# A change to a kernel

A Trainium2 kernel in raw Bass. Each change is traced through the code before it is run; then its result is given, and at the end why.

## The inputs

From the reference program:

~~~python
D_MODEL = 2048
BATCH = 1
SEQ = 256
DEPTH = 2
DEC_BATCH = 8
DEC_SEQ = 8
PAST_LEN = 2048
PAGE_SIZE = 128
N_META = 16
N_EVEN = (DEPTH + 1) // 2
N_ODD = DEPTH // 2
D_A = D_MODEL // 2
H_A = 8
BS_A = D_A // H_A
CONV_A = 4
C_RG = 8.0
D_B = D_MODEL // 2
H_B = 8
DK_B = D_B // H_B
DV_B = D_B // H_B
CHUNK_B = 64
LB_FLOOR = 1e-30
D_C = D_MODEL // 2
GROUP_C = 16
G_C = D_C // GROUP_C
P_C = 64
D_FF = ((8 * D_MODEL // 3 + 127) // 128) * 128
CONV_F = 3
EPS = 1e-6
EVEN_SPLITS = (D_A, D_A, D_B, D_B, D_B, D_B)
EVEN_SPLIT_IDX = tuple(int(v) for v in np.cumsum(EVEN_SPLITS)[:-1])
kernel_name = "hybrid_rglru_hgrn2_s5_convffn_step"
F32 = jnp.float32
~~~

The reference program's inputs, by name, type and shape:

~~~text
x_prompt: float32 [1, 256, 2048]
x_sample: float32 [8, 8, 2048]
state_a_conv: float32 [1, 8, 3, 1024]
state_a_h: float32 [1, 8, 1024]
state_b_S: float32 [1, 8, 8, 128, 128]
state_c_re: float32 [1, 8, 64, 64]
state_c_im: float32 [1, 8, 64, 64]
state_ffn_conv: float32 [2, 8, 2, 5504]
meta_tokens: float32 [16, 2048]
g_mix: float32 [2, 2048]
w_in_e: float32 [1, 2048, 6144]
conv_a_w: float32 [1, 4, 1024]
conv_a_b: float32 [1, 1024]
w_ra: float32 [1, 8, 128, 128]
b_ra: float32 [1, 8, 128]
w_ia: float32 [1, 8, 128, 128]
b_ia: float32 [1, 8, 128]
lam_a: float32 [1, 1024]
lb_logits: float32 [1, 1024]
gn_b: float32 [1, 1024]
w_out_e: float32 [1, 2048, 2048]
w_in_c: float32 [1, 2048, 1024]
lam_re: float32 [1, 64, 64]
lam_im: float32 [1, 64, 64]
log_dt: float32 [1, 64]
bmat_re: float32 [1, 64, 64, 16]
bmat_im: float32 [1, 64, 64, 16]
cmat_re: float32 [1, 64, 16, 64]
cmat_im: float32 [1, 64, 16, 64]
d_skip: float32 [1, 1024]
w_glu_v: float32 [1, 1024, 2048]
w_glu_g: float32 [1, 1024, 2048]
g_ffn: float32 [2, 2048]
w_up: float32 [2, 2048, 5504]
w_gate: float32 [2, 2048, 5504]
conv_f_w: float32 [2, 3, 5504]
conv_f_b: float32 [2, 5504]
w_down: float32 [2, 5504, 2048]
g_final: float32 [2048]
~~~

## The kernel

This version passes the check below. Parts that the changes do not touch are left out, as marked.

~~~python
import numpy as np
import concourse.bass as bass
from concourse import mybir
from contextlib import ExitStack
F32 = mybir.dt.float32
F32R = mybir.dt.float32r
U32 = mybir.dt.uint32
ALU = mybir.AluOpType
ACT = mybir.ActivationFunctionType
ds = bass.ds
P = 128
D = 2048
DC = D // P
META, SEQ = 16, 256
TP = META + SEQ
NS, LS = 8, 8
T = TP + NS * LS
DA = D // 2
HEADS = DA // P
FFC = 43
# ... lines 21 to 27 left out
G5, C5, P5 = 64, 16, 64
PAIRS = G5 // 2
CH = 16
STEP = 4
BLK = 1 + CH + NS
XW = STEP * BLK
QUARTER = PAIRS // 4
DEAD = META - 2
PCH = TP // CH
LEVELS = (0, 1, 2, 4, 8, 16, 32, 64, 128, 256)
NLV = len(LEVELS)
LVR, LVT = 16, NLV + 1
LV_HALF = {5: 1, 6: 2, 7: 4, 8: 5, 9: 7, 10: 8}
LV_END = {4: 0, 6: 3, 8: 6, 10: 9}
DECAYS = {2: (0, 168), 4: (168, 84), 8: (252, 42), 16: (294, 17), 32: (311, 8), 64: (319, 4), 128: (323, 2)}
POOL_HEAD, DVE_HEAD = 9, 12
CREDIT = 4
# ... lines 45 to 52 stand in the diff
for _name, _w in (("g_mix", 32), ("g_ffn", 32), ("g_final", 16),
                  ("conv_f_w", 258), ("conv_f_b", 86),
                  ("conv_a_w", 32), ("conv_a_b", 8), ("b_ra", 8), ("b_ia", 8), ("lam_a", 8), ("lb", 8),
                  ("gn_b", 8), ("d_skip", 8), ("a_h", 64), ("a_conv", 192)):
    COL[_name] = _n
# ... lines 58 to 61 left out
        self.eng, self.sem, self.base, self.k, self.i, self.per = eng, sem, 0, 0, None, 0
    def then(self, ins):
        ins.then_inc(self.sem, 1)
        self.k += 1
        if self.i is None:
            self.eng.wait_ge(self.sem, self.base + self.k)
        else:
            self.eng.wait_ge(self.sem, self.i * self.per + (self.base + self.k))
# ... lines 70 to 78 left out
    def enter(self, i, per, first=0):
# ... lines 80 to 85 left out
class Phase:
# ... lines 87 to 93 left out
    def group(self, i, r):
        return i * self.groups + (self.group0 + r)
# ... lines 96 to 123 left out
def build(nc, a, o):
    PH, _ = plan()
    ctx = ExitStack()
    with ctx:
        def sb(name, shape, dt=F32):
            return ctx.enter_context(nc.sbuf_tensor(name, shape, dt))
        def sem(name):
            return ctx.enter_context(nc.semaphore(name))
# ... lines 132 to 136 left out
        ident = sb("ident", [P, P])
        ones = sb("ones", [P, P])
        masks = sb("masks", [P, 4])
        rs = sb("rs", [P, T])
        ssq = sb("ssq", [P, T])
        sq = sb("sq", [P, T])
# ... lines 143 to 148 left out
        def place(name, shape, at, dt=F32):
# ... lines 150 to 153 left out
        act, at_h = place("act", [P, 16, 2, T], 0, F32R)
        h, at_u = place("h", [P, DC, 2, T], at_h, F32R)
        def union(at, *items):
            out = []
            for name, shape in items:
                t, at = place(name, shape, at)
                out.append(t)
            return out
        xin, rows = union(at_u, ("xin", [P, 3, D]), ("rows", [P, 9, P]))
        (XA, CT, IG, AA, HH, GA, Q, FZ, V, GB, SB, K, FM, QF, W, OB, TK, TV, TVM, WR, SS, SR, FE, FT, AT, AX, EM, M4, SEL, OT) = union(
# ... lines 164 to 166 left out
            ("TVM", [P, NS // 2, P]), ("WR", [P, 2, P]), ("SS", [P, NS, P]), ("SR", [P, P]), ("FE", [P, NS]),
            ("FT", [P, 368]), ("AT", [P, T]), ("AX", [P, P + 2 * CH]), ("EM", [P, 339]), ("M4", [P, NS // 2]), ("SEL", [P, 4 * LS]), ("OT", [P, 2, P]))
        slot_bytes = 2 * T * 4
        sqj, tsq, tss, DG = union(0, ("sqj", [P, 3, 4, D // 4]), ("tsq", [P, 3, 4]), ("tss", [P, 4]), ("DG", [P, 3, P]))
        XC, RT = union(14 * slot_bytes, ("XC", [P, T]), ("RT", [P, T]))
        UPW = 2 + TP + NS * (2 + LS)
# ... lines 173 to 187 stand in the diff
        sq5, = union(at_u + 4 * 8 * STEP * XW, ("sq5", [P, 2, QUARTER, 3, CH]))
        bp, bq = union(at_u + 4 * 8 * STEP * XW, ("bp", [P, PAIRS, C5]), ("bq", [P, PAIRS, C5]))
        A64 = ncva.rearrange("p s r c -> p (s r c)")[:, 0:3 * PAIRS].rearrange("p (k q) -> p k q", k=3)
        at_f = at_u + 18080
        CT1, CT2, C0, B2, AP5, eye5 = union(
            at_f, ("CT1", [P, 8, 2, P]), ("CT2", [P, 8, 2, P]), ("C0", [P, 2, PAIRS, C5]), ("B2", [P, 2, PAIRS, C5]),
            ("AP5", [P, 3, len(POWERS), PAIRS]), ("eye5", [P, C5]))
        C4, = union(at_f + 4 * (16 * P * 2 + 2 * PAIRS * C5), ("C4", [P, 2, PAIRS, C5]))
# ... lines 196 to 203 left out
        wide = [ctx.enter_context(nc.psum_tensor(f"banks{4 * i}", [P, 4, 512], F32)) for i in range(2)]
        bank = [wide[i // 4][:, i % 4, :] for i in range(8)]
        BA = (bank[3], bank[4])
        BM = (bank[5], bank[6])
        BO = bank[7]
# ... lines 209 to 215 left out
        evac = sem("evac")
# ... lines 217 to 220 left out
        ms_inv = sem("ms_inv")
# ... lines 222 to 237 left out
        past_read, past_copied_out = sem("past_read"), sem("past_copied_out")
        u_ready, s_done, inter = sem("u_ready"), sem("s_done"), sem("inter")
        sbg, oo, oms, oinv, osq, ob = sem("sbg"), sem("oo"), sem("oms"), sem("oinv"), sem("osq"), sem("ob")
        wr_in, ss_in, s_out = sem("wr_in"), sem("ss_in"), sem("s_out")
        up_in, cv0, cv2, gelu, prod = sem("up_in"), sem("cv0"), sem("cv2"), sem("gelu"), sem("prod")
# ... lines 243 to 250 stand in the diff
            sem(n) for n in ("scan5", "kconv", "quarters", "fourth", "carried", "ends5", "spread5", "fin_made", "fs_t", "fs_c", "y_made", "y5g"))
        gsig = sem("gsig")
        yg_done, y_t, y_c = sem("yg_done"), sem("y_t"), sem("y_c")
        block = ctx.enter_context(nc.Block())
# ... lines 255 to 266 left out
        def x_columns(eng, g):
            xp, xsm = a["x_prompt"][0], a["x_sample"].rearrange("s t d -> (s t) d")
            cols = slice(g * (D // 4), (g + 1) * (D // 4))
            for t, r0, r1, src in ((0, 0, META, a["meta_tokens"]), (0, META, P, xp[0:P - META]), (1, 0, P, xp[P - META:2 * P - META]),
                                   (2, 0, META, xp[2 * P - META:SEQ]), (2, META, META + NS * LS, xsm)):
                eng.dma_start(xin[r0:r1, t, cols], src[:, cols]).then_inc(x_in[g], 16)
# ... lines 273 to 284 left out
        def decays(h):
            if h == 1:
                return FM[:, 0:T]
            at, n = DECAYS[h]
# ... lines 289 to 293 left out
        EM_AT = {1: 0, 2: 168, 4: 252, 8: 294, 16: 311, 32: 319, 64: 323}
        XAs, CTs = padded(XA, 3 + TP, 3 + LS), padded(CT, 3 + TP, 3 + LS)
        UPs, CVs = padded(UP, 2 + TP, 2 + LS), padded(CV, 2 + TP, 2 + LS)
        NORMS = {"head": 0, "up00": 1, "win": 2, "up10": 3, "final": 4}
# ... lines 298 to 305 left out
        def diagonal(t, g):
            return t.rearrange("p a b (q g c) -> p (a b) q g c", q=4, g=2)[g * P5:(g + 1) * P5, :, :, g, :]
        def power(k, plane):
            return AP5[:, plane, k, :].unsqueeze(2).to_broadcast([P, PAIRS, C5])
        def times_power(eng, st, src, k, r, first, second, planes, j0=0, j1=8):
            q = slice(4 * j0, 4 * j1)
            eng.tensor_tensor(first, src[:, r, q], power(k, 1)[:, q], ALU.mult)
            st.then(eng.tensor_tensor(second, src[:, 1 - r, q], power(k, planes[r])[:, q], ALU.mult))
        def into_blocks(eng, first, second, plane):
            for g in range(2):
                rowsl = slice(g * P5, (g + 1) * P5)
                to = plane.rearrange("p j (q g c) -> p j q g c", q=4, g=2)[rowsl, :, :, g, :]
                view = lambda t: t[rowsl].rearrange("p (j q) c -> p j q c", q=4)
                ins = eng.tensor_tensor(to, view(first), view(second), ALU.add)
# ... lines 320 to 327 stand in the diff
            return copy(dst[:, :, :, 0:BLK], x[:, :, :, 3 * BLK:XW])
        @block.sync
        def _(e):
            e.dma_start(ident[:], a["c_ident"]).then_inc(consts_in, 16)
# ... lines 332 to 340 left out
            for j in range(12):
                load(ph, 0, j, a["w_in_e"][0], 8 * (j % 2), 8, columns[j // 2])
                if j == RING - 1:
                    e.dma_start(masks[:], a["c_masks"]).then_inc(rows_in, 16)
                    for q, sets in enumerate(rowsets):
                        r = 0
                        for src, n in sets if q else ():
                            e.dma_start(rows[r:r + n, q, :], src).then_inc(rows_in, 16)
# ... lines 349 to 375 left out
        def _(e):
            sc = nc.scalar
            def round_tile(ph, i, j):
                e.wait_ge(landed[j % RING], (ph.slot_use(i, j) + 1) * 16)
                e.wait_ge(used, ph.tile(i, j) + 1 + RING)
                sc.activation(wh[:, j % RING, :], raw[:, j % RING, :], ACT.Copy).then_inc(rounded, 1)
            def hi_of_x(ph, i, r, g, c):
                e.wait_ge(evac, ph.group(i, r) + 1 + BANK_CREDIT)
                sc.activation(part(h, c, 0), one(X, c), ACT.Copy, scale=prm[:, ds(c + g, 1)]).then_inc(h_hi, 1)
            def norm_root(n):
                e.wait_ge(ms_inv, n + 1)
                sc.activation(rs[:], rs[:], ACT.Sqrt).then_inc(rstd, 1)
            r = 0
            for src, n in rowsets[0]:
                e.dma_start(rows[r:r + n, 0, :], src).then_inc(gains_in, 16)
                r += n
            x_columns(e, 1)
            def row_columns(q):
# ... lines 394 to 396 left out
                sc.activation(prm[:, c0:c0 + w], RB[q % 4][:, 0:w], ACT.Copy).then_inc(rows_c, 1)
# ... lines 398 to 498 left out
            first = PH["wout"]
# ... lines 500 to 518 left out
            def store_rows(src, parts, dst_p, dst_s):
                for q, r0, n, whose, to in parts:
                    dst = dst_p if whose == "p" else dst_s
# ... lines 522 to 549 left out
            def ffn(l, gnext):
                for p, (f0, n) in enumerate(PARTS):
                    ph = PH[f"up{l}{p}"]
                    cc = l * FFC + f0
                    def up(i, first=False):
                        for j in range(4):
# ... lines 556 to 558 left out
                            if j == 1:
                                e.wait_ge(up_in, i + (cc + 1))
                                sc.activation(CV[:, 0:UPW - 2], UP[:, 2:UPW], ACT.Identity,
                                              scale=dcol("conv_f_w", i, (l * 3 + 2) * FFC + f0),
# ... lines 563 to 566 left out
                            if j == 3:
                                e.wait_ge(prod, i + (cc + 1))
                                sc.activation(part(act, i, 0), AC[:], ACT.Copy).then_inc(act_hi, 1)
# ... lines 570 to 602 left out
            def poles(b, j):
# ... lines 604 to 609 left out
                if (b, j) == (0, 3):
                    e.wait_ge(a5v, 3)
                    sc.activation(r5[:, 10, :], r5[:, 9, :], ACT.Sin)
                    sc.activation(r5[:, 11, :], r5[:, 9, :], ACT.Sin, scale=0.5).then_inc(a5a, 1)
                if (b, j) == (4, 0):
                    e.wait_ge(t5, 2)
                    for r in range(2):
                        for hb in range(2):
                            for g in range(2):
                                rowsl = slice(g * P5, (g + 1) * P5)
                                src = bank[3 + 2 * r + hb][rowsl].rearrange("p (q g c) -> p q g c", g=2, c=C5)[:, :, g, :]
                                sc.activation(C0[rowsl, r, 16 * hb:16 * hb + 16, :], src, ACT.Copy)
                    e.wait_ge(t5, 3)
                    sc.activation(st5.rearrange("p s r k -> p (s r k)"), bank[2], ACT.Copy).then_inc(c0_made, 1)
            def store_last(l):
                store_rows(orow, conv_row_parts(774, 86), o["p_f_conv"][l].rearrange("s r (c p) -> (s r c) p", p=P),
                           o["s_f_conv"][l].rearrange("s r (c p) -> (s r c) p", p=P))
            ffn(0, COL["g_mix"] + DC)
            ph = PH["win"]
            for i in range(4):
                for j in range(4):
# ... lines 631 to 661 stand in the diff
            e.wait_ge(kconv, 1)
            e.wait_ge(carried, 1)
            e.wait_ge(fourth, 1)
            def ends(u):
                q = slice(u * QUARTER, (u + 1) * QUARTER)
                sc.activation(sp5[:, u % SPREAD_RING, :, :, 3, :], SCt[:, :, q, 0:CH], ACT.Copy).then_inc(ends5, 1)
            for u in range(SPREAD_RING):
                ends(u)
            for k in range(8):
# ... lines 671 to 679 left out
                sc.activation(act[:, k, 0, :], ys, ACT.Copy).then_inc(act_hi, 1)
# ... lines 681 to 683 left out
            def glu(i):
# ... lines 685 to 693 left out
            for b, (s0, n) in enumerate(((0, 4), (4, 4), (8, 1))):
                e.wait_ge(fs_t, b + 1)
                sc.activation(io5o[:, s0:s0 + n, :].rearrange("p s n -> p (s n)"), TB[b][0:2 * PAIRS, 0:n * P], ACT.Copy).then_inc(fs_c, 1)
# ... lines 697 to 710 left out
            for c in range(DC):
                e.wait_ge(y_t, c + 1)
                sc.activation(yo[:, 0:2, c * P:(c + 1) * P], bank[c % 2][:, 0:256].rearrange("p (a n) -> p a n", a=2), ACT.Copy)
                sc.activation(yo[0:64, 2, c * P:(c + 1) * P], bank[c % 2][0:64, 256:384], ACT.Copy).then_inc(y_c, 1)
# ... lines 715 to 723 left out
        def _(e):
            gp = nc.gpsimd
            st = Steps(e, pchain)
            def square(xc):
                st.then(gp.tensor_tensor(sq[:], xc, xc, ALU.mult))
                gp.tensor_tensor(ssq[:], ssq[:], sq[:], ALU.add).then_inc(ssq_added, 1)
            e.wait_ge(once, 1)
            e.wait_ge(rows_t, 9)
            with e.Fori(0, HEADS) as i:
# ... lines 733 to 743 left out
                for s in range(1, NLV - 1):
# ... lines 745 to 753 left out
                    if s == 5:
                        e.wait_ge(s_done, i * NS + NS)
# ... lines 756 to 761 left out
                gp.tensor_tensor(K[:, 0:TP - CH], K[:, 0:TP - CH], decays(CH)[:, PCH - 1:PCH].to_broadcast([P, TP - CH]), ALU.mult)                     .then_inc(ks_end, 1)
                st.need(ends)
                e.wait_ge(tv_copied, n)
                gp.tensor_tensor(TVM[0:80], TV[0:80, 2:3, :].to_broadcast([80, NS // 2, P]),
                                 M4[0:80].unsqueeze(2).to_broadcast([80, NS // 2, P]), ALU.mult).then_inc(tvm, 1)
# ... lines 767 to 771 left out
            def squares(ph, groups, norm):
                e.wait_ge(ms_done, norm)
                st.then(gp.memset(ssq[:], 0.0))
                with e.Fori(0, ph.bodies) as i:
                    st.enter(i, 2)
                    for r in range(2):
                        e.wait_ge(evac, ph.group(i, groups[r]) + 1 + BANK_CREDIT)
# ... lines 779 to 781 left out
            def load_past(l):
                src = a["state_ffn_conv"][l].rearrange("s r (c p) -> (s r c) p", p=P)
                for q in range(6):
                    w = min(P, 688 - q * P)
                    e.dma_start(srow[0:w, q, :], src[q * P:q * P + w]).then_inc(sf_in, 16)
# ... lines 787 to 800 left out
            e.wait_ge(a_made, 1)
# ... lines 802 to 808 left out
            at = lambda n: (AP5[:, 1, n], AP5[:, 2, n])
# ... lines 810 to 814 left out
            gp.tensor_copy(tw5[:, 0], AP5[:, 1, 0]).then_inc(ap_made, 1)
            e.wait_ge(ap_made, 1)
            e.wait_ge(c0_made, 1)
            for n, to in ((1, CT1), (2, CT2)):
                st.then(gp.memset(to[:], 0.0))
                for r in range(2):
                    times_power(gp, st, C0, n - 1, r, cp[:], cq[:], OF_C)
                    st.then(into_blocks(gp, cp, cq, to[:, :, r, :]))
            squares(PH["down02"], (0, 1), 2)
# ... lines 824 to 849 stand in the diff
            gp.tensor_tensor(skip5[:], eye5[:].unsqueeze(1).to_broadcast([P, 8, C5]),
# ... lines 851 to 867 stand in the diff
            squares(PH["down12"], (0, 1), 4)
        @block.vector
        def _(e):
            v = nc.vector
# ... lines 872 to 883 left out
            def norm_inverse(n):
                e.wait_ge(ms_done, n + 1)
                st.then(v.tensor_scalar(rs[:], BO[:, 0:T], 1.0 / D, EPS, ALU.mult, ALU.add))
                v.reciprocal(rs[:], rs[:]).then_inc(ms_inv, 1)
# ... lines 888 to 890 left out
            v.memset(tiny[:, 11, 2:3], 0.0).then_inc(evac, BANK_CREDIT)
            v.memset(tiny[:, 11, 3:4], 0.0).then_inc(inter, 1)
            v.memset(tiny[:, 11, 4:5], 0.0).then_inc(s_done, NS)
# ... lines 894 to 897 left out
            for w in EM_AT:
                n = P // (2 * w)
                at = EM_AT[w]
# ... lines 901 to 907 left out
            for r0, u0 in ((0, 0), (32, 2), (64, 4)):
                own = ident[r0:r0 + 32, CH + u0 * LS:CH + (u0 + 4) * LS].rearrange("p (m w) -> p m w", w=LS)
# ... lines 910 to 964 left out
            def head(i, ended):
                n = i + 1
                def level(s):
                    h, src = LEVELS[s], BA[s % 2]
# ... lines 969 to 989 left out
                for j in range(12):
# ... lines 991 to 1011 left out
                    if j == 7:
# ... lines 1013 to 1016 left out
                        past = prm[:, COL["a_conv"]:COL["a_conv"] + 192].rearrange("p (s r c) -> p s r c", r=3, c=HEADS)
# ... lines 1018 to 1041 left out
            def chain(i):
                e.wait_ge(u_ready, 3 * i + 3)
                e.wait_ge(inter, i + 2)
                for u in range(NS):
                    kv, at = (BM[0], u) if u < 2 else (BM[1], u - 2) if u < 6 else (BO, u - 6)
# ... lines 1047 to 1091 left out
            first = PH["wout"]
# ... lines 1093 to 1113 left out
            def poles(b, j):
# ... lines 1115 to 1156 left out
                if (b, j) == (2, 3):
# ... lines 1158 to 1172 left out
                    v.tensor_reduce(eye5[:], ident[:].rearrange("p (q c) -> p c q", q=8), mybir.AxisListType.X, ALU.add) \
                        .then_inc(cx_made, 1)
            def ffn(l, gnext, norm_next):
                for p, (f0, n) in enumerate(PARTS):
# ... lines 1177 to 1180 left out
                    def up(i, first=False):
                        for j in range(4):
# ... lines 1183 to 1190 left out
                            if j == 1:
# ... lines 1192 to 1194 left out
                                v.tensor_tensor(UPs[:, :, 2:2 + LS], samples(pv), samples(rs), ALU.mult).then_inc(evac, 1)
# ... lines 1196 to 1205 left out
                            if j == 3:
                                multiplied(ph, i, 3)
                                v.tensor_tensor(GT[:], bank[1][:, 0:T], rs[:], ALU.mult).then_inc(evac, 1)
                                e.wait_ge(evac, ph.group(i, 1) + 1 + BANK_CREDIT)
# ... lines 1210 to 1238 left out
                    for i in range(unrolled):
                        down(i)
                    with e.Fori(unrolled, ph.bodies - end) as i:
                        down(i)
                    if end:
# ... lines 1244 to 1249 stand in the diff
                    split_tile(ph, i, j)
# ... lines 1251 to 1260 stand in the diff
                        e.wait_ge(u5_zero, 1)
                        for to, x, y in zip(blocked(U5[:, i * 2 + j // 2, :]), by_block(bank[ph.bank(j // 2)]), by_block(rs)):
# ... lines 1263 to 1292 stand in the diff
            for m in range(1, 4):
                complex_step(g0[:, :, 0], g1[:, :, 0], AP5[:, 1:2, 6, :].unsqueeze(2).to_broadcast(four),
                             AP5[:, 0::2, 6, :].unsqueeze(2).to_broadcast(four), group[:, :, :, m - 1, :])
                st.then(v.tensor_tensor(group[:, :, :, m, :], group[:, :, :, m, :], g0[:, :, 0], ALU.add))
# ... lines 1297 to 1344 left out
            with e.Fori(0, ph.bodies) as i:
                st.enter(i, 2)
                for j in range(4):
                    if j % 2:
# ... lines 1349 to 1351 left out
                        v.tensor_tensor(one(X, c), one(X, c), VT[:], ALU.add).then_inc(evac, 2)
# ... lines 1353 to 1364 left out
        def _(e):
# ... lines 1366 to 1435 left out
            def head(i, ended):
                n = i + 1
                for j in range(12):
# ... lines 1439 to 1445 left out
                    half = None
                    if j in LV_HALF:
                        half = lambda: level(i, LV_HALF[j])
                    elif j == 0 and ended:
                        half = lambda: keys_turned(i - 1)
# ... lines 1451 to 1547 left out
            e.wait_ge(evac, ph.group(0, 0) + BANK_CREDIT - 2)
            early(ph, 0, keys_turned)
            e.wait_ge(evac, ph.group(0, 0) + BANK_CREDIT - 1)
# ... lines 1551 to 1554 left out
            e.wait_ge(evac, ph.group(0, 0) + BANK_CREDIT)
            for t in range(2, 8):
                half = None
                if t == 2:
                    half = lambda: end_of(HEADS - 1, 5)
# ... lines 1560 to 1569 left out
            def past_turned(l, qs):
                for q in qs:
# ... lines 1572 to 1574 left out
                    pe.transpose(TB[q % 4][:, 0:w], srow[0:w, q, :], ident[0:w, 0:w]).then_inc(sf_t, 1)
            def last_turned(l, qs):
                flat = NCF.rearrange("p s r f -> p (s r f)")
                for q in qs:
# ... lines 1579 to 1581 left out
                    pe.transpose(TB[q % 4][0:w, 0:P], flat[:, q * P:q * P + w], ident[:]).then_inc(nc_t, 1)
# ... lines 1583 to 1585 left out
            for q, src in enumerate((flatn[:, 0:P], flatn[:, P:216], hlast.rearrange("p s c -> p (s c)"))):
                pe.transpose(TB[q][0:src.shape[1], 0:P], src, ident[:]).then_inc(nc_t, 1)
# ... lines 1588 to 1595 left out
            def poles(b, j):
# ... lines 1597 to 1601 left out
                if (b, j) == (3, 3):
                    e.wait_ge(cx_made, 1)
                    for r in range(2):
                        for m in range(8):
                            ins = pe.transpose(bank[3 + 2 * r + m // 4][:, m % 4 * P:(m % 4 + 1) * P], CX[:, r, m, :], ident[:])
                    ins.then_inc(t5, 1)
                    e.wait_ge(b2_made, 1)
                    e.wait_ge(in5, 16 * 9)
# ... lines 1610 to 1629 stand in the diff
                    ph = PH[f"up{l}{p}"]
                    def up(i, first=False):
                        for j in range(4):
                            if j % 2 == 0:
                                free(ph, i, j // 2)
                            if first and j < 2:
                                e.wait_ge(h_lo, split_h - (DC // 2 if j == 0 else 1))
                            tile(ph, i, j, 8, from_h(8 * (j % 2)), ph.bank(j // 2), j % 2 == 0, j % 2 == 1, None, l * (DEAD if j < 2 else META),
                                 (lambda: e.wait_ge(h_lo, split_h)) if first and j == 1 else None)
# ... lines 1639 to 1673 left out
            ph = PH["win"]
            def win(i, first=False):
                for j in range(4):
                    if j % 2 == 0:
                        free(ph, i, j // 2)
# ... lines 1679 to 1706 stand in the diff
                for t in range(STEP):
                    for q in range(4):
                        ins = pe.matmul(YB(j)[32 * q:32 * q + 32, t * XW:STEP * XW], K5[32 * q:32 * q + 32, t, j, :],
                                        U5[32 * q:32 * q + 32, j, 0:(STEP - t) * XW], start=t == 0, stop=False)
# ... lines 1711 to 1725 stand in the diff
                    e.wait_ge(ends5, k // 2 + 1)
                for t in range(STEP):
                    for r in range(2):
                        for q in range(4):
                            out = YB(k)[32 * q:32 * q + 32, t * XW:(t + 1) * XW].rearrange("p (i x) -> p i x", x=BLK)[:, :, 1:PCH]
# ... lines 1731 to 1735 left out
            def glu(i):
# ... lines 1737 to 1786 left out
~~~

## The check

Each version is built for the chip and then run in the instruction-level simulator with its race detector on. The run must end, and the outputs must be finite and agree with the reference within bounds. A version can fail by a data race, a semaphore race, a deadlock, NaN or inf, wrong values, a read of memory that it has not written, or a refusal by the build. The simulator fills memory that was never written with NaN and refuses most reads of bytes that still belong to an earlier tile.

## Change 1, to the kernel above

~~~diff
--- before.py
+++ after.py
@@ -45,8 +45,10 @@
 BANK_CREDIT = 3
 WOUT_BANK = (0, 1, 2, 4)
 YS_RING, SPREAD_RING = 3, 3
-BX_TURNED = [(0, 3), (1, 3), (2, 2), (3, 1)]
-BX_COPIED = [(1, 0), (2, 0), (2, 3), (3, 2)]
+TURNED = {(0, 2): 0, (0, 3): 1, (1, 1): 2, (1, 3): 3, (2, 2): 4, (2, 3): 5, (3, 1): 6, (3, 2): 7}
+FOUR_PAIRS = PAIRS // 2
+SCANNED = {(2, 1): ((0, 1),), (2, 2): ((0, 2), (0, 3)), (3, 0): ((1, 1), (1, 2)), (3, 1): ((1, 3),)}
+X_TAKEN = {(1, 3): (0,), (2, 0): (1, 2), (2, 1): (3,)}
 POWERS = (1, 2, 3, 4, 8, 12, 16, 32, 48)
 COL = {}
 _n = 0
@@ -173,15 +175,18 @@
         UP, CV, GT, AC, SF, NCF, srow, orow = union(
             at_u, ("UP", [P, UPW]), ("CV", [P, UPW]), ("GT", [P, T]), ("AC", [P, T]),
             ("SF", [P, NS * 2, FFC]), ("NCF", [P, 1 + NS, 2, FFC]), ("srow", [P, 6, P]), ("orow", [P, 7, P]))
-        BT, BX, st5 = union(0, ("BT", [P, 8, STEP, 2, P]), ("BX", [P, 2, 8, P]), ("st5", [P, NS, 2, PAIRS]))
+        BT, BX, m0, m1, st5, xsA = union(
+            0, ("BT", [P, 4, STEP, 2, P]), ("BX", [P, 2, 4, P]), ("m0", [P, 2, QUARTER * BLK]), ("m1", [P, 2, QUARTER * BLK]),
+            ("st5", [P, NS, 2, PAIRS]), ("xsA", [P, 2, FOUR_PAIRS, XW]))
+        C3, = union(4 * 4 * STEP * 2 * P, ("C3", [P, 2, PAIRS, C5]))
         cq, = union(14 * slot_bytes, ("cq", [P, PAIRS, C5]))
         cp, = union(at_u + 11424, ("cp", [P, PAIRS, C5]))
-        m0, m1 = union(0, ("m0", [P, 2, 2 * QUARTER * BLK]), ("m1", [P, 2, 2 * QUARTER * BLK]))
-        SCt, g0, g1 = union(8 * slot_bytes, ("SCt", [P, 2, PAIRS, PCH]), ("g0", [P, 2, 3, 4, PAIRS]), ("g1", [P, 2, 3, 4, PAIRS]))
+        SCt, g0 = union(8 * slot_bytes, ("SCt", [P, 2, PAIRS, PCH]), ("g0", [P, 2, 3, 4, PAIRS]))
+        g1, = union(0, ("g1", [P, 2, 3, 4, PAIRS]))
         ys5, = union(8 * slot_bytes + 4352, ("ys5", [P, YS_RING, T]))
-        CT3 = BX.rearrange("p r j n -> p (r j) n").rearrange("p (j r) n -> p j r n", r=2)
-        xs, CT4, SC, fin5 = union(at_h, ("xs", [P, 2, PAIRS, XW]), ("CT4", [P, 8, 2, P]), ("SC", [P, PCH, 2, PAIRS]),
-                                  ("fin5", [P, 1 + NS, 2, PAIRS]))
+        xsB, CT3, CT4, SC, fin5 = union(at_h, ("xsB", [P, 2, FOUR_PAIRS, XW]), ("CT3", [P, 8, 2, P]), ("CT4", [P, 8, 2, P]),
+                                        ("SC", [P, PCH, 2, PAIRS]), ("fin5", [P, 1 + NS, 2, PAIRS]))
+        halves5 = (xsA, xsB)
         io5o, = union(4 * 16 * P * STEP, ("io5o", [2 * PAIRS, 9, P]))
         U5, K5 = union(at_u, ("U5", [P, 8, STEP * XW]), ("K5", [P, STEP, 8, 2 * C5]))
         sp5, = union(at_u, ("sp5", [P, SPREAD_RING, 2, QUARTER, 4, CH]))
@@ -243,8 +248,9 @@
         sf_in, sf_t, sf_c = sem("sf_in"), sem("sf_t"), sem("sf_c")
         nc_t, nc_c, nc_v = sem("nc_t"), sem("nc_c"), sem("nc_v")
         in5, a5v, a5a, t5, x5, x5a, x5v, st_in = (sem(n) for n in ("in5", "a5v", "a5a", "t5", "x5", "x5a", "x5v", "st_in"))
-        a_made, b2_made, cx_made, c0_made, ap_made, ct_made = (sem(n) for n in ("a_made", "b2_made", "cx_made", "c0_made", "ap_made", "ct_made"))
-        ct4_zero, ct4_made, c4_made, skip_made = sem("ct4_zero"), sem("ct4_made"), sem("c4_made"), sem("skip_made")
+        a_made, b2_made, cx_made, c0_made, ap_made = (sem(n) for n in ("a_made", "b2_made", "cx_made", "c0_made", "ap_made"))
+        ct_zero, ct34_made, c4_made, c3_made, skip_made = (sem(n) for n in ("ct_zero", "ct34_made", "c4_made", "c3_made", "skip_made"))
+        st_a, sc_a = sem("st_a"), sem("sc_a")
         u5_zero, bx_made, bx_used, bt_t, bt_c, k_spread, k_made = (
             sem(n) for n in ("u5_zero", "bx_made", "bx_used", "bt_t", "bt_c", "k_spread", "k_made"))
         scan5, kconv, quarters, fourth, carried, ends5, spread5, fin_made, fs_t, fs_c, y_made, y5g = (
@@ -320,8 +326,8 @@
             return ins
         OF_B, OF_C = (0, 2), (2, 0)
         def take_x(copy, j):
-            src = wide[(j + 1) % 2]
-            dst = xs[:, :, 4 * j:4 * j + 4, :].rearrange("p r q x -> p q r x")
+            src = wide[1 if j < 4 else (j + 1) % 2]
+            dst = halves5[j // 4][:, :, j % 4 * 4:j % 4 * 4 + 4, :].rearrange("p r q x -> p q r x")
             x = src[:, :, 0:2 * XW].rearrange("p q (r x) -> p q r x", r=2)
             copy(dst[:, :, :, BLK:BLK + PCH], x[:, :, :, 0:PCH])
             copy(dst[:, :, :, 2 * BLK:XW], x[:, :, :, BLK:3 * BLK])
@@ -631,31 +637,39 @@
                     round_tile(ph, i, j)
                     if i == 0 and j == 1:
                         norm_root(NORMS["win"])
-                    if (i, j) in BX_COPIED:
-                        k = BX_COPIED.index((i, j))
-                        for b in range(4):
-                            r, hb = b // 2, b % 2
-                            e.wait_ge(bt_t, 4 * k + b + 1)
-                            sc.activation(BT[:, 4 * hb:4 * hb + 4, k, r, :], bank[2 + b].rearrange("p (j n) -> p j n", j=4),
+                    if (i, j) in TURNED:
+                        k = TURNED[i, j]
+                        for r in range(2):
+                            e.wait_ge(bt_t, 2 * k + r + 1)
+                            sc.activation(BT[:, :, k % STEP, r, :], bank[4 + k % 2 * 2 + r].rearrange("p (j n) -> p j n", j=4),
                                           ACT.Copy).then_inc(bt_c, 1)
+                    for m in X_TAKEN.get((i, j), ()):
+                        e.wait_ge(x5, m + 1)
+                        take_x(lambda to, x: sc.activation(to, x, ACT.Copy), m).then_inc(x5a, 1)
             e.wait_ge(k_made, 1)
             e.wait_ge(c4_made, 1)
             for g in range(2):
                 ins = sc.activation(K5.rearrange("p k j n -> p (k j) n")[:, :, g * C5:(g + 1) * C5],
-                                    bank[6].rearrange("p (m c) -> p m c", c=C5), ACT.Copy, scale=masks[:, g:g + 1])
+                                    bank[2].rearrange("p (m c) -> p m c", c=C5), ACT.Copy, scale=masks[:, g:g + 1])
             ins.then_inc(k_spread, 1)
-            for j in range(8):
+            for j in range(4, 8):
                 e.wait_ge(x5, j + 1)
                 take_x(lambda to, x: sc.activation(to, x, ACT.Copy), j).then_inc(x5a, 1)
-            e.wait_ge(ct4_zero, 1)
-            for g in range(2):
-                rowsl = slice(g * P5, (g + 1) * P5)
-                for r in range(2):
-                    ins = sc.activation(CT4[rowsl, :, r, :].rearrange("p j (q g c) -> p j q g c", q=4, g=2)[:, :, :, g, :],
-                                        C4[rowsl, r].rearrange("p (j q) c -> p j q c", q=4), ACT.Copy)
-            ins.then_inc(ct4_made, 1)
+            for n, (to, src, ready) in enumerate(((CT3, C3, c3_made), (CT4, C4, c4_made))):
+                e.wait_ge(ready, 1)
+                e.wait_ge(ct_zero, n + 1)
+                for g in range(2):
+                    rowsl = slice(g * P5, (g + 1) * P5)
+                    for r in range(2):
+                        ins = sc.activation(to[rowsl, :, r, :].rearrange("p j (q g c) -> p j q g c", q=4, g=2)[:, :, :, g, :],
+                                            src[rowsl, r].rearrange("p (j q) c -> p j q c", q=4), ACT.Copy)
+                ins.then_inc(ct34_made, 1)
+            e.wait_ge(scan5, 2)
+            sc.activation(SC[:, :, :, 0:FOUR_PAIRS].rearrange("p c r q -> p r q c"), xsA[:, :, :, 3 * BLK:3 * BLK + PCH], ACT.Copy).then_inc(sc_a, 1)
             e.wait_ge(scan5, 4)
-            sc.activation(fin5[:, 1:1 + NS].rearrange("p s r q -> p r q s"), xs[:, :, :, XW - NS:XW], ACT.Copy)
+            for n, x in enumerate(halves5):
+                sc.activation(fin5[:, 1:1 + NS, :, n * FOUR_PAIRS:(n + 1) * FOUR_PAIRS].rearrange("p s r q -> p r q s"),
+                              x[:, :, :, XW - NS:XW], ACT.Copy)
             e.wait_ge(quarters, 1)
             sc.activation(SCt[:, :, :, 0:PCH:4], SC[:, 0:PCH:4].rearrange("p c r q -> p r q c"), ACT.Copy).then_inc(fourth, 1)
             sc.activation(fin5[:, 0], SC[:, PCH - 1], ACT.Copy).then_inc(fin_made, 1)
@@ -824,26 +838,32 @@
             e.wait_ge(evac, PH["win"].group(0, 0) + BANK_CREDIT)
             e.wait_ge(out_dma, 16 * (STORES_A + STORES_F))
             gp.memset(U5[:], 0.0).then_inc(u5_zero, 1)
+            past = lambda x, n: gp.tensor_copy(x[:, :, :, BLK + PCH:2 * BLK],
+                                               st5[:, :, :, n * FOUR_PAIRS:(n + 1) * FOUR_PAIRS].rearrange("p s r q -> p r q s"))
+            past(xsA, 0).then_inc(st_a, 1)
             st.then(gp.memset(BX[:], 0.0))
-            for g in range(2):
-                rowsl = slice(g * P5, (g + 1) * P5)
-                ins = gp.tensor_copy(diagonal(BX, g), B2[rowsl].rearrange("p r (j q) c -> p (r j) q c", q=4))
-            ins.then_inc(bx_made, 1)
-            e.wait_ge(bx_made, 1)
-            ip, iq = (BT[:, :, STEP - 1, r, 0:4 * C5].rearrange("p j (q c) -> p j q c", q=4) for r in range(2))
-            for k in range(1, STEP):
-                times_power(gp, st, B2, k - 1, 0, bp[:], bq[:], OF_B)
-                gp.tensor_tensor(ip, B2[:, 1].rearrange("p (j q) c -> p j q c", q=4), power(k - 1, 1).rearrange("p (j q) c -> p j q c", q=4), ALU.mult)
-                st.then(gp.tensor_tensor(iq, B2[:, 0].rearrange("p (j q) c -> p j q c", q=4),
-                                         power(k - 1, 2).rearrange("p (j q) c -> p j q c", q=4), ALU.mult))
-                e.wait_ge(bx_used, k)
-                into_blocks(gp, bp, bq, BX[:, 0])
-                for g in range(2):
-                    rowsl = slice(g * P5, (g + 1) * P5)
-                    to = BX[:, 1].rearrange("p j (q g c) -> p j q g c", q=4, g=2)[rowsl, :, :, g, :]
-                    ins = gp.tensor_tensor(to, ip[rowsl], iq[rowsl], ALU.add)
+            half = lambda t: t[:, 0:FOUR_PAIRS]
+            other = lambda t: t[:, FOUR_PAIRS:PAIRS]
+            for n in range(2 * STEP):
+                k, j0 = n % STEP, 4 * (n // STEP)
+                own = slice(4 * j0, 4 * j0 + FOUR_PAIRS)
+                if k == 0:
+                    if n:
+                        e.wait_ge(bx_used, n)
+                    for g in range(2):
+                        rowsl = slice(g * P5, (g + 1) * P5)
+                        for r in range(2):
+                            to = BX[rowsl, r].rearrange("p j (q g c) -> p j q g c", q=4, g=2)[:, :, :, g, :]
+                            ins = gp.tensor_copy(to, B2[rowsl, r, own].rearrange("p (j q) c -> p j q c", q=4))
+                else:
+                    times_power(gp, st, B2, k - 1, 0, half(bp), half(bq), OF_B, j0, j0 + 4)
+                    gp.tensor_tensor(other(bp), B2[:, 1, own], power(k - 1, 1)[:, own], ALU.mult)
+                    st.then(gp.tensor_tensor(other(bq), B2[:, 0, own], power(k - 1, 2)[:, own], ALU.mult))
+                    e.wait_ge(bx_used, n)
+                    into_blocks(gp, half(bp), half(bq), BX[:, 0])
+                    ins = into_blocks(gp, other(bp), other(bq), BX[:, 1])
                 ins.then_inc(bx_made, 1)
-                e.wait_ge(bx_made, k + 1)
+                e.wait_ge(bx_made, n + 1)
             for r in range(2):
                 times_power(gp, st, C0, 3, r, C4[:, r], bq[:], OF_C)
                 st.then(gp.tensor_tensor(C4[:, r], C4[:, r], bq[:], ALU.add))
@@ -851,17 +871,19 @@
                              prm[:, COL["d_skip"]:COL["d_skip"] + 8].unsqueeze(2).to_broadcast([P, 8, C5]), ALU.mult).then_inc(skip_made, 1)
             gp.memset(sq[:, 0:1], 0.0).then_inc(c4_made, 1)
             e.wait_ge(c4_made, 1)
-            e.wait_ge(bx_used, STEP)
             e.wait_ge(ms_done, 3)
-            for j0 in (0, 4):
-                first, second = (t[:, 0:16 * C5].rearrange("p (q c) -> p q c", c=C5) for t in (sq, ssq))
-                for r in range(2):
-                    times_power(gp, st, C0, 2, r, first, second, OF_C, j0, j0 + 4)
-                    st.then(into_blocks(gp, first, second, CT3[:, j0:j0 + 4, r, :]))
-            gp.memset(sq[:, 0:1], 0.0).then_inc(ct_made, 1)
+            e.wait_ge(bx_used, 2 * STEP)
+            for r in range(2):
+                for j0 in (0, 4):
+                    own = slice(4 * j0, 4 * j0 + FOUR_PAIRS)
+                    second = sq[:, 0:FOUR_PAIRS * C5].rearrange("p (q c) -> p q c", c=C5)
+                    times_power(gp, st, C0, 2, r, C3[:, r, own], second, OF_C, j0, j0 + 4)
+                    st.then(gp.tensor_tensor(C3[:, r, own], C3[:, r, own], second, ALU.add))
+            gp.memset(sq[:, 0:1], 0.0).then_inc(c3_made, 1)
             e.wait_ge(evac, PH["glu"].group(0, 0) + BANK_CREDIT)
-            gp.tensor_copy(xs[:, :, :, BLK + PCH:2 * BLK], st5.rearrange("p s r q -> p r q s")).then_inc(st_in, 1)
-            gp.memset(CT4[:], 0.0).then_inc(ct4_zero, 1)
+            past(xsB, 1).then_inc(st_in, 1)
+            for to in (CT3, CT4):
+                gp.memset(to[:], 0.0).then_inc(ct_zero, 1)
             e.wait_ge(y_made, 8)
             load_past(1)
             squares(PH["glu"], (1, 3), 3)
@@ -1244,6 +1266,31 @@
                         for r in range(2):
                             add_to_x(ph, ph.bodies - 1, r, 2 + r)
             ffn(0, COL["g_mix"] + DC, 2)
+            def complex_step(prod0, prod1, re, ims, prev):
+                v.tensor_tensor(prod0, re, prev, ALU.mult)
+                st.then(v.tensor_tensor(prod1[:, ::-1], ims[:, ::-1], prev, ALU.mult))
+                st.then(v.tensor_tensor(prod0, prod0, prod1, ALU.add))
+            def scan_step(u, i):
+                q, xs = slice(u * QUARTER, (u + 1) * QUARTER), halves5[u // 2]
+                own = slice(u % 2 * QUARTER, (u % 2 + 1) * QUARTER)
+                if i == 1:
+                    e.wait_ge(x5a, 2 * u + 2)
+                    e.wait_ge(st_a, 1)
+                n = PCH if i == 1 else PCH + NS
+                prev, cur = (xs[:, :, own, BLK * k:BLK * k + n] for k in (i - 1, i))
+                A0 = AP5[:, 1:2, 3, q].unsqueeze(3).to_broadcast([P, 2, QUARTER, n])
+                A1 = AP5[:, 0::2, 3, q].unsqueeze(3).to_broadcast([P, 2, QUARTER, n])
+                m = lambda t: t[:, :, 0:QUARTER * n].rearrange("p r (q c) -> p r q c", c=n)
+                complex_step(m(m0), m(m1), A0, A1, prev)
+                if i < 3:
+                    st.then(v.tensor_tensor(cur, cur, m(m0), ALU.add))
+                elif u < 2:
+                    v.tensor_tensor(cur, cur, m(m0), ALU.add).then_inc(scan5, 1)
+                    e.wait_ge(scan5, u + 1)
+                else:
+                    v.tensor_tensor(SC[:, :, :, q].rearrange("p c r q -> p r q c"), cur[:, :, :, 0:PCH], m(m0)[:, :, :, 0:PCH], ALU.add)
+                    v.tensor_tensor(cur[:, :, :, PCH:n], cur[:, :, :, PCH:n], m(m0)[:, :, :, PCH:n], ALU.add).then_inc(scan5, 1)
+                    e.wait_ge(scan5, u + 1)
             ph = PH["win"]
             for i in range(ph.bodies):
                 for j in range(4):
@@ -1251,10 +1298,12 @@
                     if i == 0 and j == 1:
                         norm_inverse(NORMS["win"])
                         e.wait_ge(out_dma, 16 * (STORES_A + STORES_F))
-                    if (i, j) == (3, 2):
-                        e.wait_ge(bx_used, STEP)
+                    for u, k in SCANNED.get((i, j), ()):
+                        scan_step(u, k)
+                    if (i, j) == (3, 3):
+                        e.wait_ge(bx_used, 2 * STEP)
                         e.wait_ge(skip_made, 1)
-                        first = bank[6][:, 0:8 * C5].rearrange("p (j c) -> p j c", c=C5)
+                        first = bank[2][:, 0:8 * C5].rearrange("p (j c) -> p j c", c=C5)
                         v.tensor_tensor(first, first, skip5[:], ALU.add).then_inc(k_made, 1)
                     if j % 2:
                         multiplied(ph, i, j)
@@ -1263,30 +1312,10 @@
                             ins = v.tensor_tensor(to, x, y, ALU.mult)
                         ins.then_inc(evac, 1)
             e.wait_ge(st_in, 1)
-            def complex_step(prod0, prod1, re, ims, prev):
-                v.tensor_tensor(prod0, re, prev, ALU.mult)
-                st.then(v.tensor_tensor(prod1[:, ::-1], ims[:, ::-1], prev, ALU.mult))
-                st.then(v.tensor_tensor(prod0, prod0, prod1, ALU.add))
-            def scan_pairs(u0, u1):
-                q = slice(u0 * QUARTER, u1 * QUARTER)
-                nq = (u1 - u0) * QUARTER
-                e.wait_ge(x5a, 2 * u1)
-                for i in range(1, 4):
-                    n = PCH if i == 1 else PCH + NS
-                    prev, cur = (xs[:, :, q, BLK * k:BLK * k + n] for k in (i - 1, i))
-                    A0 = AP5[:, 1:2, 3, q].unsqueeze(3).to_broadcast([P, 2, nq, n])
-                    A1 = AP5[:, 0::2, 3, q].unsqueeze(3).to_broadcast([P, 2, nq, n])
-                    m = lambda t: t[:, :, 0:nq * n].rearrange("p r (q c) -> p r q c", c=n)
-                    complex_step(m(m0), m(m1), A0, A1, prev)
-                    if i < 3:
-                        st.then(v.tensor_tensor(cur, cur, m(m0), ALU.add))
-                    else:
-                        v.tensor_tensor(SC[:, :, :, q].rearrange("p c r q -> p r q c"), cur[:, :, :, 0:PCH], m(m0)[:, :, :, 0:PCH], ALU.add)
-                        v.tensor_tensor(cur[:, :, :, PCH:n], cur[:, :, :, PCH:n], m(m0)[:, :, :, PCH:n], ALU.add).then_inc(scan5, u1 - u0)
-                        e.wait_ge(scan5, u1)
-            scan_pairs(0, 1)
-            scan_pairs(1, 2)
-            scan_pairs(2, 4)
+            for u in (2, 3):
+                for k in range(1, 4):
+                    scan_step(u, k)
+            e.wait_ge(sc_a, 1)
             e.wait_ge(x5, 8)
             group = SC[:, 1:PCH].rearrange("p (g m) r q -> p r g m q", m=4)
             four = [P, 2, 4, PAIRS]
@@ -1610,20 +1639,41 @@
                     for s in range(NS):
                         ins = pe.transpose(bank[2][:, s * 64:(s + 1) * 64], io5[:, s, :], ident[0:64, 0:64])
                     ins.then_inc(t5, 1)
-            def tables(k):
-                e.wait_ge(bx_made, k + 1)
-                if k:
-                    e.wait_ge(bt_c, 4 * k)
-                for b in range(4):
+            def tables(n):
+                k, j0 = n % STEP, 4 * (n // STEP)
+                e.wait_ge(bx_made, n + 1)
+                if n == 1:
+                    e.wait_ge(ms_inv, NORMS["win"] + 1)
+                if n >= 2:
+                    e.wait_ge(bt_c, 2 * n - 2)
+                if n == STEP:
+                    e.wait_ge(x5a, 4)
+                for r in range(2):
                     for m in range(4):
-                        ins = pe.transpose(bank[2 + b][:, m * P:(m + 1) * P], BX[:, b // 2, 4 * (b % 2) + m, :], ident[:])
+                        ins = pe.transpose(bank[4 + n % 2 * 2 + r][:, m * P:(m + 1) * P], BX[:, r, m, :], ident[:])
                     ins.then_inc(bt_t, 1)
-                for j in range(8):
+                for j in range(4):
                     for r in range(2):
                         for q in range(4):
-                            ins = pe.matmul(bank[6][32 * q:32 * q + 32, (8 * k + j) * C5:(8 * k + j + 1) * C5],
-                                            BX[:, r, j, 32 * q:32 * q + 32], C0[:, r, 4 * j + q, :], start=r == 0, stop=r == 1)
+                            at = (8 * k + j0 + j) * C5
+                            ins = pe.matmul(bank[2][32 * q:32 * q + 32, at:at + C5],
+                                            BX[:, r, j, 32 * q:32 * q + 32], C0[:, r, 4 * (j0 + j) + q, :], start=r == 0, stop=r == 1)
                 ins.then_inc(bx_used, 1)
+            def inputs(j):
+                to = wide[1 if j < 4 else (j + 1) % 2]
+                for r in range(2):
+                    for t in range(STEP):
+                        for q in range(4):
+                            ins = pe.matmul(to[:, q, r * XW:(r + 1) * XW], BT[32 * q:32 * q + 32, j % 4, STEP - 1 - t, r, :],
+                                            U5[32 * q:32 * q + 32, j, t * XW:(t + 1) * XW], start=t == 0, stop=t == STEP - 1)
+                ins.then_inc(x5, 1)
+            def inputs_early(j):
+                if j == 0:
+                    e.wait_ge(evac, PH["win"].group(1, 1) + 1 + BANK_CREDIT)
+                    e.wait_ge(bt_c, 2 * STEP)
+                else:
+                    e.wait_ge(x5a, j)
+                inputs(j)
             def ffn(l):
                 split_h = DC * (2 if l == 0 else 4)
                 for p, (f0, n) in enumerate(PARTS):
@@ -1679,28 +1729,25 @@
                     if first and j < 2:
                         e.wait_ge(h_lo, 3 * DC - (DC // 2 if j == 0 else 1))
                     tile(ph, i, j, 8, from_h(8 * (j % 2)), ph.bank(j // 2), j % 2 == 0, j % 2 == 1,
+                         (lambda: inputs_early(2 * j)) if i == 2 and j < 2 else None,
                          before_last=(lambda: e.wait_ge(h_lo, 3 * DC)) if first and j == 1 else None)
                     if first and j == 1:
                         mean_squares(NORMS["win"])
-                    if (i, j) in BX_TURNED:
-                        tables(BX_TURNED.index((i, j)))
+                    if i == 2 and j < 2:
+                        inputs_early(2 * j + 1)
+                    if (i, j) in TURNED:
+                        tables(TURNED[i, j])
             win(0, True)
             for i in range(1, ph.bodies):
                 win(i)
-            e.wait_ge(evac, PH["glu"].group(0, 0) + BANK_CREDIT - 2)
             e.wait_ge(bt_c, 4 * STEP)
+            inputs(4)
+            e.wait_ge(evac, PH["glu"].group(0, 0) + BANK_CREDIT)
             e.wait_ge(k_spread, 1)
-            for j in range(8):
-                if j == 1:
-                    e.wait_ge(evac, PH["glu"].group(0, 0) + BANK_CREDIT)
-                if j >= 2:
-                    e.wait_ge(x5a, j - 1)
-                for r in range(2):
-                    for t in range(STEP):
-                        for q in range(4):
-                            ins = pe.matmul(wide[(j + 1) % 2][:, q, r * XW:(r + 1) * XW], BT[32 * q:32 * q + 32, j, STEP - 1 - t, r, :],
-                                            U5[32 * q:32 * q + 32, j, t * XW:(t + 1) * XW], start=t == 0, stop=t == STEP - 1)
-                ins.then_inc(x5, 1)
+            inputs(5)
+            for j in (6, 7):
+                e.wait_ge(x5a, j - 1)
+                inputs(j)
             e.wait_ge(x5a, 8)
             YB = lambda k: bank[(4 + k) % 8]
             for j in range(8):
@@ -1711,15 +1758,14 @@
             ins.then_inc(kconv, 1)
             def read_out(k, t, r, q, out, states, stop):
                 return pe.matmul(out, CTs5[t][:, k, r, 32 * q:32 * q + 32], states, start=False, stop=stop)
-            e.wait_ge(ct_made, 1)
-            e.wait_ge(ct4_made, 1)
+            e.wait_ge(ct34_made, 2)
             for k in range(8):
                 if k % 2 == 0:
                     e.wait_ge(scan5, k // 2 + 1)
                 for t in range(STEP):
                     for r in range(2):
                         for q in range(4):
-                            read_out(k, t, r, q, YB(k)[32 * q:32 * q + 32, t * XW:t * XW + 3 * BLK], xs[:, r, 4 * k + q, 0:3 * BLK], False)
+                            read_out(k, t, r, q, YB(k)[32 * q:32 * q + 32, t * XW:t * XW + 3 * BLK], halves5[k // 4][:, r, 4 * (k % 4) + q, 0:3 * BLK], False)
             for k in range(8):
                 if k % 2 == 0:
                     e.wait_ge(spread5, k // 2 + 1)
~~~

### Trace

1. Hunks in order.
   - Constants: `TURNED` (8 half-tables), `FOUR_PAIRS` = 16, `SCANNED`, `X_TAKEN`.
   - Layout: `BT` and `BX` halved. `m0`, `m1`, `st5`, `xsA` and `C3` go into the union at byte 0. `g1` moves to 0. `xsB`, `CT3`, `CT4`, `SC`, `fin5` sit at `at_h`.
   - Semaphores: `ct_zero`, `ct34_made`, `c3_made`, `st_a`, `sc_a` added; `ct_made`, `ct4_zero`, `ct4_made` removed.
   - `take_x`: banks 4-7 for j < 4, destination in `halves5`.
   - ScalarE: turned copies, early `take_x`, `CT3`/`CT4` placing, an early `SC` copy, `fin5` in two halves.
   - GpSimd: eight `BX` fills, `C3`, two `past` copies.
   - VectorE: `scan_step` inside `win`, skip add moved to bank 2.
   - TensorE: `tables` on banks 4-7 and 2, `inputs`, `inputs_early`, waits and reads of `halves5`.

2. Byte offsets. T = 272 + 64 = 336, so `slot_bytes` = 2·336·4 = 2688. `act` fills 0..43008, `at_h` = 43008 and `at_u` = 86016. BLK = 25, XW = 100, PCH = 17, PAIRS = 32, QUARTER = 8.
   - `BT` 4·4·2·128·4 = 16384: 0..16384.
   - `BX` 4096: 16384..20480.
   - `m0` 2·200·4 = 1600: ..22080. `m1`: ..23680.
   - `st5` 8·2·32·4 = 2048: 23680..25728.
   - `xsA` 2·16·100·4 = 12800: 25728..38528.
   - `SCt` at 8·2688 = 21504, 2·32·17·4 = 4352: ..25856. `g0` 3072: 25856..28928.
   
   `SCt` and `g0` now share bytes with `xsA`, and `st5` has moved down from 40960. Each needs an order.

3. PSUM and the table counts. `tables(n)` writes banks 4,5 for even n and 6,7 for odd n. For n ≥ 2 it waits `bt_c` ≥ 2n−2, which is all copies through table n−2. n = 2 waits 2 (table 0) and n = 7 waits 12 (table 5), so bank reuse is ordered. ScalarE waits `bt_t` 2k+r+1, with the same bank expression. At n = 4, `e.wait_ge(x5a, 4)` lets inputs 0-3 leave `BT` and banks 4-7 before the second half overwrites them. For n = 1, `ms_inv` ≥ `NORMS["win"]` + 1 is met after VectorE's `rs` step from BO (bank 7), the step preceding the reciprocal. This closes.

4. Does the early input path deadlock? TensorE at (2,0) runs `inputs_early(0)`, which needs `bt_c` 8, that is tables 0-3. Those are at (0,2), (0,3), (1,1), (1,3), all earlier; ScalarE copies the last at (1,3), then takes x 0 there. `inputs_early(1)` needs `x5a` 1, taken by ScalarE at (1,3). Inputs 2 and 3 need x5a 2 and 3, taken at (2,0). ScalarE's x 3 is at (2,1). At (2,2) `tables(4)` needs x5a 4, which ScalarE reached at (2,1). VectorE's scan u = 0 at (2,1) waits x5a 2. `round_tile` waits `used` for an earlier tile by RING, whose value is left out. No cycle shows in the printed lines.

5. `BX` fills on GpSimd: n = 0 fills after the memset, n = 4 waits `bx_used` 4, the others wait `bx_used` n. TensorE increments `bx_used` once per table, on its last matmul. The off-diagonal zeros survive since only diagonal blocks are rewritten. `C3` at 16384..20480 overlays `BX` exactly, behind `e.wait_ge(bx_used, 2 * STEP)`. Closed.

6. `SC` quarters 0 and 1: scan_step u < 2 writes into `xsA`, and ScalarE copies chunks after `scan5` ≥ 2 and signals `sc_a`. VectorE waits `sc_a` before working on `group`. u = 2,3 write `SC` directly. The columns 3·BLK..3·BLK+17 are copied before any chain step changes them. Closed.

7. Is `xsA` dead when `g0` is first written? After the scans VectorE runs
   `e.wait_ge(sc_a, 1)`, `e.wait_ge(x5, 8)`, then `for m in range(1, 4): complex_step(g0[:, :, 0], ...)`. The first instruction writes `g0` plane 0, bytes 25856..26368, and plane 1 from 27392. `xsA` pair 0 (r = 0) holds 25728..26128 and pair 1 26128..26528.
   
   TensorE reads them in the first read-out loop: `halves5[k // 4][:, r, 4 * (k % 4) + q, 0:3 * BLK]`. For k = 0, r = 0, q = 0 this is 25728..26028, which overlaps `g0`. That loop starts after `x5a` 8, the K5 matmuls and `ct34_made` 2. `x5` ≥ 8 says only that the input matmuls finished, and those come before the read-out on TensorE. Nothing in the first read-out loop has a `then_inc`, and VectorE waits for no later TensorE increment before it writes `g0`. TensorE in turn waits only on `scan5` for k, never on the `g0` work. The architecture page of the Trainium skill says that engines run in parallel and synchronise only through semaphores; these two accesses have no edge. The write and the read of `xsA` are unordered: a data race on SBUF.

8. Does ScalarE add to it? `fin5` reads `xsA` columns 92..100 after `scan5` 4. Pair 0 at r = 0 gives bytes 26096..26128, inside `g0` plane 0. VectorE passes its waits on `sc_a` and `x5`, neither of which follows the `fin5` copy. A second unordered pair. `SCt` written by ScalarE also reaches 25856, over pair 0's first 128 bytes (32 columns), which TensorE reads in the same loop.

9. `st5` at 23680..25728 lies in `act` slots 8 and 9 (21504..26880). It is written by ScalarE in `poles` at (4,0), which is defined before `ffn(0, ...)`; the printed `win` loop does not call it, so its use is within that `ffn`. The call line is left out. The up phase writes `part(act, i, 0)` from i = 0. The names up00 and down02 as the last down give three parts of 43 tiles in at most 16 slots, so the last part has at least 43 − 32 = 11 slots and covers 8 and 9. If `poles` runs in an up phase or an earlier part, later `act` writes destroy `st5`. If it runs in down02, the down matmuls of bodies after 4 still read slot 9 while ScalarE writes `st5`, with `t5`, which ScalarE waits for there, raised earlier. Formerly `st5` stood at 40960, in slot 15. This looks like another conflict, earlier in time, though the call site is unseen.

10. `cq` at 37632..39680 meets `xsA`'s tail up to 38528. `cq` is used by GpSimd when making CT1/CT2, behind `st.then` waits, and `xsA` is first written later behind the win evac wait. Closed. `g1` at 0..3072 overlays `BT`; `x5` ≥ 8 covers the last `BT` read. Closed.

11. Weighing. The table, bank and deadlock questions close. The `g0`/`xsA` overlap is certain from printed lines: same bytes, a write on VectorE against reads on TensorE and ScalarE, and no semaphore between them. The `st5` placement probably conflicts even earlier, either as a race with the down matmuls or as a clobber. Both point first at the race detector; wrong values are the second possibility. The forecast is a data race.

Verdict before the run: it fails with a data race (chance of passing: 5 in 100).

### Result

The version failed with a data race.

~~~text
RaceCondition: Single-core race (core 0)
READ(act_49) without proper synchronization with prior op WRITE(st5_101) which is Activation instruction #660, but this READ is only synchronized with Activation instructions through #649.
Prior Instruction I-1759 : ACT Activation wait:S[t5]>=3 out=[dt.float32@st5_101_set:[[512, 128], [1, 512]]] in=[dt.float32@banks0_set+1024:[[2048, 128], [1, 512]], 0, 1, 0] func=ActivationFunctionType.Copy  update:S[c0_made]++1
Current Instruction I-8380 :  PE Matmult out=[dt.float32@banks0_set:[[2048, 128], [1, 336]]] in=[dt.float32r@act_49_set+5712:[[10752, 128], [1, 336]], dt.float32r@wh_set+2176:[[4096, 128], [1, 128]]] start_tensor_calc=False stop_tensor_calc=False tile_size=(128, 128) tile_position=(0, 0) 
~~~

## Trying a fix

Step 9 found it: element 5712 is byte 22848, slot 8's second plane to 24192, and `st5` starts at 23680. Unsynchronized: that read and Activation #660 (synced through #649). The patch restores 40960; step 7's `g0`/`xsA` race, with step 8's pairs, is mended by disjoint bytes.

~~~diff
--- before.py
+++ after.py
@@ -176,12 +176,13 @@
             at_u, ("UP", [P, UPW]), ("CV", [P, UPW]), ("GT", [P, T]), ("AC", [P, T]),
             ("SF", [P, NS * 2, FFC]), ("NCF", [P, 1 + NS, 2, FFC]), ("srow", [P, 6, P]), ("orow", [P, 7, P]))
-        BT, BX, m0, m1, st5, xsA = union(
-            0, ("BT", [P, 4, STEP, 2, P]), ("BX", [P, 2, 4, P]), ("m0", [P, 2, QUARTER * BLK]), ("m1", [P, 2, QUARTER * BLK]),
-            ("st5", [P, NS, 2, PAIRS]), ("xsA", [P, 2, FOUR_PAIRS, XW]))
+        BT, BX, m0, m1 = union(
+            0, ("BT", [P, 4, STEP, 2, P]), ("BX", [P, 2, 4, P]), ("m0", [P, 2, QUARTER * BLK]), ("m1", [P, 2, QUARTER * BLK]))
+        xsA, st5 = union(at_h - 4 * (2 * FOUR_PAIRS * XW + NS * 2 * PAIRS),
+                         ("xsA", [P, 2, FOUR_PAIRS, XW]), ("st5", [P, NS, 2, PAIRS]))
         C3, = union(4 * 4 * STEP * 2 * P, ("C3", [P, 2, PAIRS, C5]))
         cq, = union(14 * slot_bytes, ("cq", [P, PAIRS, C5]))
         cp, = union(at_u + 11424, ("cp", [P, PAIRS, C5]))
-        SCt, g0 = union(8 * slot_bytes, ("SCt", [P, 2, PAIRS, PCH]), ("g0", [P, 2, 3, 4, PAIRS]))
-        g1, = union(0, ("g1", [P, 2, 3, 4, PAIRS]))
+        SCt, = union(8 * slot_bytes, ("SCt", [P, 2, PAIRS, PCH]))
+        g0, g1 = union(0, ("g0", [P, 2, 3, 4, PAIRS]), ("g1", [P, 2, 3, 4, PAIRS]))
         ys5, = union(8 * slot_bytes + 4352, ("ys5", [P, YS_RING, T]))
         xsB, CT3, CT4, SC, fin5 = union(at_h, ("xsB", [P, 2, FOUR_PAIRS, XW]), ("CT3", [P, 8, 2, P]), ("CT4", [P, 8, 2, P]),
~~~

`xsA` takes 28160..40960 and `st5` 40960..43008, ending at `at_h`. `SCt` ends at 25856; `g0` and `g1` take 0..6144 of `BT`, dead after `x5` 8. `cq` and `io5o` still share bytes with `xsA`, but lie before its first write and likely after the read-out. The chief risk is hidden: the place where `tile` calls `inputs_early` is left out, and ScalarE waits for input 0 before rounding (2, 0), so a deadlock could surface. Chance of passing: 70 in 100.

The patched version passed the check.

The run bears out the layout: no race, and no deadlock from `inputs_early` in the simulator (the patched version was not run on a chip). The patch cures the fault and gives up none of the change. The `g0` move was not tested alone, so the pass does not prove it needed. The forecast omits some sharings: `ys5` (25856..29888) still overlaps `xsA` from 28160, and `XC` and `RT` (37632..40320) lie inside `xsA`; their order rests likely on left-out lines.

## Why change 1 failed

The deciding rule, that engines run in parallel and synchronise only through semaphores, stands in the architecture page of the Trainium skill. Before the change `st5` followed a `BT` and a `BX` of twice the size, which put it inside slot 15. Presumably the last part leaves that slot unused; `PARTS` is left out. A chip could be harmed: matmuls reading slot 8 after the copy take `st5` as activations (not run).

The trace in hindsight. The headline cause was not the one reported. Step 7 led with `g0` over `xsA`; step 9 had the real cause, but step 11 ranked it only probable.

Step 1 is false in a detail: "`C3` go into the union at byte 0"; it has its own union at 16384, as step 5 uses.

Steps 7 and 8 stand in the code, though no run reported them. The patched version keeps `g0` and `SCt` clear of `xsA`.

Step 9 rested on an unseen call site and on guessed parts; the message settles that a read of slot 8 comes after the copy in the run, with no order between the two. Step 4's ring was left out; the pass of the patched version answers that doubt in the simulator.

To carry over. When a union is repacked, recompute the byte range of every member that follows the changed sizes, and test an early-written one such as `st5` against the slots of the older buffer that are still in use at that moment. Shared bytes are safe where the last use of the old contents is ordered before the first write of the new.
